# A change to a kernel

A Trainium2 kernel in raw Bass. Each change is traced through the code before it is run; then its result is given, and at the end why.

## The inputs

From the reference program:

~~~python
D_MODEL = 1024
BATCH = 1
SEQ = 512
DEPTH = 2
MLA_HEADS = 8
QK_NOPE_DIM = 64
QK_ROPE_DIM = 32
V_HEAD_DIM = 64
Q_LORA_RANK = 384
KV_LORA_RANK = 256
ROPE_THETA = 10000.0
Q_BLOCK = 128
MLA_WIDTH = MLA_HEADS * V_HEAD_DIM
POOL_WINDOWS = (2, 4, 8, 16)
POOL_GROUP_DIM = 64
POOL_WIDTH = len(POOL_WINDOWS) * POOL_GROUP_DIM
SG_HEADS = 4
SG_HEAD_DIM = 64
SG_WIDTH = SG_HEADS * SG_HEAD_DIM
SG_CHUNK = 128
D_MIX = MLA_WIDTH + POOL_WIDTH + SG_WIDTH
IN_COLS = Q_LORA_RANK + KV_LORA_RANK + QK_ROPE_DIM + POOL_WIDTH + 2 * SG_WIDTH
D_FF = -(-(8 * D_MODEL) // (3 * 256)) * 256
EPS = 1e-6
GRID_W = 64
CTX_LEN = 256
N_EVEN = (DEPTH + 1) // 2
N_ODD = DEPTH // 2
H_A = 4
DK_A = 128
DV_A = 128
H_B = 4
DK_B = 64
DV_B = 128
CONV_W = 3
CHUNK = 32
MIX_W = H_A * DV_A + H_B * DV_B
N_HEADS_C = 8
N_KV_C = 2
GROUP_C = N_HEADS_C // N_KV_C
HEAD_DIM = 128
AXIS_DIM = HEAD_DIM // 2
D_QKV_C = (N_HEADS_C + 2 * N_KV_C) * HEAD_DIM
D_FF_2 = ((8 * D_MODEL // 3 + 255) // 256) * 256
def setup_inputs(seed=0):
    out = dict(first_inputs(seed))
    for name, value in second_inputs(seed + 1).items():
        if name != "x":
            out[name + "_2"] = value
    return out
def setup_inputs(seed=0):
    import zlib
    import numpy as np
    out = dict(_drawn_inputs(seed))
    spreads = {}
    factors = {'q_norm': 8.0,
     'kv_norm': 6.834,
     'norm_g_2': 2.742,
     'hgrn_lb_2': 4.798,
     'ab_out_g_2': 8.0,
     'attn_qk_g_2': 8.0}
    for name, (base, spread) in spreads.items():
        noise = np.random.default_rng([zlib.crc32(name.encode()), seed]).standard_normal(out[name].shape)
        drawn = base * np.exp(spread * noise) if base else spread * noise
        out[name] = __import__('jax').numpy.asarray(drawn.astype(out[name].dtype))
    for name, factor in factors.items():
        out[name] = (out[name] * factor).astype(out[name].dtype)
    return out
~~~

## The kernel

This version passes the check below. Parts that the changes do not touch are left out, as marked.

~~~python
from contextlib import ExitStack, contextmanager
import numpy as np
import concourse.bass as bass
from concourse import mybir
F32 = mybir.dt.float32
F32R = mybir.dt.float32r
I32 = mybir.dt.int32
ALU = mybir.AluOpType
ACT = mybir.ActivationFunctionType
AX = mybir.AxisListType
P = 128
PICKED = 12
SIDE = 16
SHIFT = 0
T = 512
TC = 256
D = 1024
KD = D // P
DEPTH = 2
EPS = 1e-6
QL, KVL, ROPE, POOLW, SGW = 384, 256, 32, 256, 256
NH, NOPE, VD = 8, 64, 64
# ... lines 23 to 26 left out
FT = F // P
# ... lines 28 to 37 left out
    def did(self, engine, *names):
        self.n[engine] = self.n.get(engine, 0) + 1
        self.also(engine, *names)
        return 1
# ... lines 42 to 45 left out
    def at(self, engine, name, i=None):
        marks, bodies = self.known
        if not marks:
            return 1
        n, loop = marks[engine, name]
        if loop is None:
            return n
        body, times = bodies[engine, loop]
        return n + (times - 1 if i is None else i) * body
# ... lines 55 to 69 left out
    def turns(self, engine, handle, name, times, done=0):
# ... lines 71 to 78 left out
def tables():
    cols = {}
# ... lines 81 to 98 left out
    row, column = (t // 64).astype(np.float32), (t % 64).astype(np.float32)
# ... lines 100 to 112 left out
    same = s // CHUNK == q // CHUNK
# ... lines 114 to 117 left out
    place = np.zeros((P, 8, P))
# ... lines 119 to 128 left out
    at, parts = {}, []
    for name, a in cols.items():
        a = np.ascontiguousarray(a, np.float32)
        at[name] = (sum(x.shape[1] for x in parts), a.shape[1])
        parts.append(a)
    return np.concatenate(parts, axis=1), at
def build(nc, a, out, scratch, known):
    tally = Tally(known)
    did, at, now = tally.did, tally.at, tally.now
    ctx = ExitStack()
    with ctx:
        lowest = (nc.sbuf_base + 63) // 64 * 64
        top = nc.sbuf_base + nc.sbuf_bytes_remaining
        def size(shape):
            return 4 * int(np.prod(shape[1:]))
        def place(name, shape, dtype, offset):
            assert offset + size(shape) <= top, (name, offset, top)
            return nc.alloc_sbuf_tensor_at(name, list(shape), dtype, offset=offset)
        cursor = [lowest]
        def keep(name, shape, dtype=F32):
            t = place(name, shape, dtype, cursor[0])
            cursor[0] += (size(shape) + 31) // 32 * 32
            return t
        def lay(start, *wanted):
            made = []
            for name, shape, dtype in wanted:
                made.append(place(name, shape, dtype, start))
                start += (size(shape) + 63) // 64 * 64
            return (*made, start)
# ... lines 158 to 161 left out
        ncol, eps = keep("ncol", [P, 40]), keep("eps", [P, 1])
        WH1 = keep("WH1", [P, SLOT + SIDE], F32R)
        g_mix, g_ffn, g_final, rope_cols = keep("g_mix", [P, DEPTH, KD]), keep("g_ffn", [P, DEPTH, KD]), keep("g_final", [P, KD]), keep("rope_cols", [P, 4])
        WL0 = keep("WL0", [P, SLOT + SIDE], F32R)
        g_q, g_kv, g_pool = keep("g_q", [P, DEPTH, QL // P]), keep("g_kv", [P, DEPTH, KVL // P]), keep("g_pool", [P, DEPTH, 2])
        conv, g_ab = keep("conv", [P, 3, 4]), keep("g_ab", [P, KD])
        WL1 = keep("WL1", [P, SLOT + SIDE], F32R)
        cvec, squared_x, lbs, lbn = keep("cvec", [P, KD, 2]), keep("squared_x", [P, 2, 4]), keep("lbs", [P, 2, HA]), keep("lbn", [P, 2, HA])
        dec = keep("dec", [P, 2, 4])
        WH, WL = (WH0, WH1), (WL0, WL1)
        sq = keep("sq", [P, 2, T])
# ... lines 173 to 185 stand in the diff
        pool_edge, bsel, b_s, w_n, e = lay(arena, ("pool_edge", [P, 34], F32), ("bsel", [33, P], F32), ("b_s", [33, 2, P], F32), ("w_n", [P, 2, P], F32))
        assert e <= arena + size([P, 2, T])
# ... lines 188 to 194 left out
        vtok, _ = lay(end, ("vtok", [P, 4, NH * VD], F32))
        pm, pt0, send = lay(vend, ("pm", [P, 4, T], F32), ("pt0", [P, 4, T], F32))
        pt1, _ = lay(latents, ("pt1", [P, 4, T], F32))
        pt2, _ = lay(latents + size([P, 3, T]) * 2, ("pt2", [P, 4, T], F32))
        pt = (pt0, pt1, pt2)
        prow, vstage = lay(vend, ("prow", [P, 2, T + 2 * PAD], F32))
        pw, pd, vr, _ = lay(vstage, ("pw", [P, 2, T + 2 * PAD], F32), ("pd", [P, 2, T], F32), ("vr", [P, 16], F32))
        vsq, _ = lay(vstage, ("vsq", [P, 4 * SGW], F32))
        qT, kend = lay(send, ("qT", [P, NH, T], F32))
        kT, end1 = lay(kend, ("kT", [P, NH, T], F32))
        posi, posf, posn, _ = lay(send, ("posi", [P, T], I32), ("posf", [P, T], F32), ("posn", [P, T], F32))
        smx, _ = lay(end1, ("smx", [P, 4, 4], F32))
        FH, FL, silu, _ = lay(stage, ("FH", [P, QUARTERS[0], T], F32R), ("FL", [P, QUARTERS[0], T], F32R), ("silu", [P, 2, T], F32))
        w_s, w_sT, w_p, sgrow, _ = lay(stage + 76 * 1024, ("w_s", [P, 4, P], F32), ("w_sT", [P, 4, P], F32),
                                       ("w_p", [P, 2, P], F32), ("sgrow", [P, SGW], F32))
# ... lines 210 to 214 left out
        place_r, _ = lay(lasting2 - size([P, P]) - size([P, 8, P]), ("place_r", [P, 8, P], F32R))
        silu1, _ = lay(arena, ("silu1", [P, 2, T], F32))
        FH1, FL1, ctxend = lay(lasting2, ("FH1", [P, QUARTERS[0], T], F32R), ("FL1", [P, QUARTERS[0], T], F32R))
        cH, cL, ctxT1, _ = lay(lasting2, ("cH", [P, KD, TC], F32R), ("cL", [P, KD, TC], F32R), ("ctxT1", [P, KD, TC], F32))
        ctxin2, _ = lay(lasting2, ("ctxin2", [P, 2, D], F32))
        ctxin, _ = lay(stage + 76 * 1024, ("ctxin", [P, 2, D], F32))
# ... lines 221 to 305 left out
        gained, _ = lay(ctxend + 24 * 1024, ("gained", [P, 4, T], F32))
        ctxT, _ = lay(PT_.part, ("ctxT", [P, KD, TC], F32))
        ra_wk, rb_em, _ = lay(arena, ("ra_wk", [P, T], F32), ("rb_em", [P, T], F32))
# ... lines 309 to 319 left out
        j_y, j_tail = lay(j_end, ("j_y", [P, KD, T], F32))
        j_qH, _ = lay(j_end, ("j_qH", [P, NH, T], F32R))
        j_kH, c_kH, _ = lay(j_tail, ("j_kH", [P, 2, T], F32R), ("c_kH", [P, 2, TC], F32R))
        c_kL, _ = lay(arena, ("c_kL", [P, 2, TC], F32R))
        j_kL, _ = lay(lasting, ("j_kL", [P, 2, T], F32R))
        j_qL, _ = lay(lasting + size([P, 2, T]) + size([P, 4, 2 * P]), ("j_qL", [P, NH, T], F32R))
        five_rows = {"t": lay(PT_.five_at, ("t_five", [P, 5, T], F32))[0],
                     "m": lay(j_tail + size([P, 2, T]) + size([P, 2, TC]), ("m_five", [P, 5, T], F32))[0]}
        in_parts = lambda g: (j_qH[:, g, :], j_qL[:, g, :]) if g < NH else (j_kH[:, g - NH, :], j_kL[:, g - NH, :])
        PM = Pass("m", T, lasting + SHIFT)
        xin, _ = lay(latents, ("xin", [P, 4, D], F32))
        xtok, _ = lay(lasting + 28 * 1024 + SHIFT, ("xtok", [P, 4, D], F32))
        gdiag, _ = lay(arena, ("gdiag", [P, KD, P], F32))
        G = [ctx.enter_context(nc.psum_tensor(f"G{i}", [P, 512], F32)) for i in range(4)]
        pairs = [ctx.enter_context(nc.psum_tensor(name, [P, 1024], F32)) for name in ("SS", "MM")]
        S, M = ([pair[:, 512 * i:512 * i + 512] for i in range(2)] for pair in pairs)
        JOINT = [pair[:, T - TC:T + T] for pair in pairs]
# ... lines 337 to 342 stand in the diff
            return G[(i + 2) % 3]
        VALUES = (G[0], G[1], G[3], G[3])
        HALF_SLOTS = (rstd[:, 0:TC], sq[:, 0, 0:TC], sq[:, 0, TC:T], sq[:, 1, 0:TC], sq[:, 1, TC:T], rstd[:, TC:T], sq[:, 0, 0:TC], sq[:, 0, TC:T])
# ... lines 346 to 348 left out
        pe_done, act_done, dve_done = sem("pe_done"), sem("act_done"), sem("dve_done")
# ... lines 350 to 376 left out
        for name, n, cols in names:
# ... lines 378 to 395 left out
        for name, places in (("b0", (some, most, most, range(4))), ("t", (range(8),) * 3)):
# ... lines 397 to 399 left out
            flush[name, len(places) - 1] = (len(half_of) // 2 - 2, 2 if name == "b0" else 4)
# ... lines 401 to 406 left out
            return WH[c % 2][:, SIDE:SIDE + SLOT] if c in beside else WH[c % 2][:, 0:SLOT]
        def low(c):
# ... lines 409 to 415 stand in the diff
        block = ctx.enter_context(nc.Block())
        passes = {"c": (0, 0, 1), "t": (1, 0, 0), "k": (2, 1, 1), "m": (3, 1, 0)}
        def shift(p, part):
            _, l, v = passes[p]
            return lambda k: mod[:, l, part * KD + k, v:v + 1]
        UNITS = 4 * HA
        def unit(u):
            h, d, p = u // 4, u // 2 % 2, u % 2
            half = 1 - p if d else p
            return h, d, p, half, slice(half * TC, half * TC + TC)
        HEADS = (NH, NH + 1, *range(NH))
# ... lines 427 to 429 left out
        def _(sp):
# ... lines 431 to 480 left out
            def column(dst, src, loaded=consts_loaded):
                sp.dma_start(dst, src, allow_slow_non_contiguous=True).then_inc(loaded, 16)
            def small_operands_0():
                for l in range(DEPTH):
                    column(g_pool[:, l, :], a["pool_scale"][l].rearrange("(k p) -> p k", p=P), pooling_loaded)
                for l in range(DEPTH):
                    column(g_ffn[:, l, :], a["ffn_norm"][l].rearrange("(k p) -> p k", p=P))
                column(g_final[:, :], a["final_norm"].rearrange("(k p) -> p k", p=P))
                for v, name in enumerate(("c_2", "c_ctx_2")):
                    src = a[name][0] if name == "c_2" else a[name]
                    column(cvec[:, :, v:v + 1].rearrange("p k o -> p (k o)"), src.rearrange("(k p) -> p k", p=P))
# ... lines 492 to 499 stand in the diff
            def small_operands_2():
# ... lines 501 to 508 stand in the diff
                    column(conv[:, r, :], a["ab_conv_2"][0, r].rearrange("(k p) -> p k", p=P))
                column(g_ab[:, :], a["ab_out_g_2"][0].rearrange("(k p) -> p k", p=P))
                column(g_qk[:, :], a["attn_qk_g_2"][0].rearrange("r p -> p r"))
                column(gate_b[:, :], a["ab_gate_b_2"][0].rearrange("g h -> (g h)").rearrange("(p o) -> p o", o=1))
# ... lines 513 to 581 left out
        def _(pool):
            c0, n = a["at"]["ident"]
            pool.dma_start(ident[:, :], a["tables"][:, c0:c0 + n]).then_inc(early_loaded, 16)
            nc.gpsimd.memset(ones[:, :], 1.0).then_inc(pool_done, 1)
            nc.gpsimd.memset(eps[:, :], EPS).then_inc(pool_done, 1)
            def sides(l):
# ... lines 588 to 605 left out
                pool.dma_start(sgrow[:, :], a["sg_norm"][l:l + 1, :].broadcast_to([P, SGW])).then_inc(sides_loaded, 16)
# ... lines 607 to 615 left out
            pool.dma_start(posi[:, :], a["positions"][0:1, :].broadcast_to([P, T])).then_inc(turns_loaded, 16)
# ... lines 617 to 624 left out
            pool.wait_ge(pe_done, at("pe", "b1.att.scores"))
            pool.dma_start(ctxin[:, :, :], a["ctx_2"][0].rearrange("(t p) d -> p t d", p=P)).then_inc(ctx_loaded, 16)
            pool.wait_ge(pe_done, at("pe", f"b1.pv{NH // 2 - 1}"))
# ... lines 628 to 634 left out
            pool.wait_ge(pe_done, at("pe", "b1.dn.last"))
# ... lines 636 to 657 left out
        def _(act):
            def here():
                return now("act")
# ... lines 661 to 671 left out
            def square(n, k, src, fresh):
# ... lines 673 to 677 left out
                nc.scalar.activation(sq[:, k % 2, 0:src.shape[-1]], src, ACT.Square).then_inc(act_done, did("act", f"{n}.sq{k}"))
            stats_before = [None]
            def root(n, count, width, bank=M[0]):
                if n == "m.n1":
                    act.wait_ge(pe_done, at("pe", f"{n}.sq{KD - 1}"))
                    nc.scalar.activation(rstd[0:1, :], M[0][0:1, :], ACT.Copy).then_inc(act_done, did("act", f"{n}.row"))
# ... lines 684 to 691 stand in the diff
                nc.scalar.activation(ncol[:, 12:16], squared_x[:, int(n == "m"), :], ACT.Sqrt, bias=eps[:, 0:1], scale=1.0 / D)\
                    .then_inc(act_done, did("act", f"{n}.n2.root"))
                root_before[0] = f"{n}.n2.bc"
            root_before = [None]
            def added_square(n, k, src, fresh):
                fresh(k)
                if k == 0:
                    if stats_before[0]:
                        act.wait_ge(pe_done, at("pe", stats_before[0]))
                    dst = RUNNING[n][:, :] if n in RUNNING else rstd[:, 0:src.shape[-1]]
# ... lines 702 to 711 left out
            def rounded(n, K, H, free, cols=T, shift=None, k0=0, temp=ht, late=None, late_at=None, then=None):
                for k in range(k0, K):
# ... lines 714 to 718 left out
                    if shift:
                        nc.scalar.activation(H[:, k, 0:cols], scaled_rows(n, temp, k, cols), ACT.Identity, bias=shift(k)).then_inc(act_done, did("act", f"{n}.H{k}"))
# ... lines 721 to 746 left out
            def first_mixing(l):
# ... lines 748 to 798 left out
                nc.scalar.activation(vr[:, :], vr[:, :], ACT.Sqrt).then_inc(act_done, did("act", f"{n}.vr"))
# ... lines 800 to 813 left out
                for h in range(NH):
# ... lines 815 to 819 left out
                    nc.scalar.activation(kT[0:NOPE, h, :], G[(h // 2 + 3) % 4][r:r + 64, :], ACT.Copy, scale=MLA_SCALE).then_inc(act_done, did("act", f"{n}.kn{h}"))
# ... lines 821 to 1149 left out
            def latent_recurrence():
# ... lines 1151 to 1190 left out
                for u in range(UNITS + 2):
# ... lines 1192 to 1202 left out
                    if u == HA + 1:
                        act.wait_ge(dve_done, at("dve", "t.h.sums"))
                        nc.scalar.activation(ncol[:, 0:16], ncol[:, 0:16], ACT.Sqrt, bias=eps[:, 0:1], scale=1.0 / P)\
                            .then_inc(act_done, did("act", "t.h.root"))
# ... lines 1207 to 1222 left out
            def head_square(k):
# ... lines 1224 to 1226 left out
                nc.scalar.activation(rstd[:, :], PT_.qa[:, k, :], ACT.Square).then_inc(act_done, did("act", f"t.hs{k}"))
# ... lines 1228 to 1236 left out
            def row_root(h):
                act.wait_ge(act_done, here())
                nc.scalar.activation(ncol[:, 20:24], ncol[:, 16:20], ACT.Sqrt, bias=eps[:, 0:1], scale=1.0 / P).then_inc(act_done, did("act", f"t.hr{h}"))
# ... lines 1240 to 1251 left out
            def ended_square(k):
                if k == 0:
                    act.wait_ge(pe_done, at("pe", stats_before[0]))
                if k >= 6:
                    act.wait_ge(dve_done, at("dve", f"c.y2.ad{k - 5}"))
                act.wait_ge(dve_done, at("dve", f"c.down3.{k}"))
                nc.scalar.activation(HALF_SLOTS[k], PC.y2[:, k, :], ACT.Square).then_inc(act_done, did("act", f"c.y2.sq{k}"))
# ... lines 1259 to 1293 left out
            def projected(n, y, N, K, after=()):
                c = first[f"{n}.o"]
                for k in range(K):
                    act.wait_ge(pe_done, at("pe", f"{n}.o{k}"))
                    nc.scalar.activation(y[:, k, :], out_bank(n, k)[:, 0:N], ACT.Copy).then_inc(act_done, did("act", f"{n}.y{k}"))
                    if n != "c":
                        added_square(f"{n}.y1", k, y[:, k, :], lambda k: act.wait_ge(act_done, at("act", f"{n}.y{k}")))
                        if k == 0:
                            act.wait_ge(dve_done, at("dve", f"{n}.cols"))
                        if k >= 3:
                            act.wait_ge(dve_done, at("dve", f"{n}.y1.cad{k - 2}"))
                        nc.scalar.activation(five_rows[n][:, k % 2, :] if k else S[0][:, :], y[:, k, :], ACT.Square, scale=mcols[:, passes[n][0], 1, k:k + 1])\
                            .then_inc(act_done, did("act", f"{n}.y1.c{k}"))
# ... lines 1307 to 1311 left out
            def ended(n, y, N, which):
                if which == 1:
                    stats(f"{n}.y1", KD, None, None, N, k0=KD)
                else:
                    stats(f"{n}.y2", KD, lambda k: y[:, k, :], lambda k: act.wait_ge(dve_done, at("dve", f"{n}.down3.{k}")), N, k0=6)
# ... lines 1317 to 1320 left out
            def second_half(ps, x, between=iter(())):
# ... lines 1322 to 1324 left out
                feed_forward(n, ps.silu, N, between, (f"{n}.y2", lambda n, k: (ps.y2[:, k, :], lambda k: act.wait_ge(dve_done, at("dve", f"{n}.down3.{k}")))))
# ... lines 1326 to 1343 left out
            turned = lambda g: j_qc[:, g, :] if g < NH else j_kl[:, g - NH, :]
            def head(j):
# ... lines 1346 to 1349 left out
                nc.scalar.activation(turned(g), G[j % 4][:, :], ACT.Copy).then_inc(act_done, did("act", f"m.h{g}"))
            def head_squares(i, b):
                g = HEADS[2 * i + b]
                if i:
                    act.wait_ge(pe_done, at("pe", f"m.p{i - 1}.sum"))
# ... lines 1355 to 1357 left out
                nc.scalar.activation(sq[:, b, :], turned(g), ACT.Square).then_inc(act_done, did("act", f"m.nh{g}"))
            def head_high(g):
                act.wait_ge(dve_done, at("dve", f"m.rot{g}"))
                nc.scalar.activation(in_parts(g)[0], turned(g), ACT.Copy).then_inc(act_done, did("act", f"m.gH{g}"))
            for g in range(2):
                act.wait_ge(dve_done, at("dve", f"k.kn{g}"))
                nc.scalar.activation(c_kH[:, g, :], kc[:, g, :], ACT.Copy).then_inc(act_done, did("act", f"m.cH{g}"))
# ... lines 1365 to 1371 stand in the diff
                    head_squares(i, b)
                if i >= 2:
# ... lines 1374 to 1384 stand in the diff
                head_high(HEADS[NH - 4 + b])
            for k in range(4):
# ... lines 1387 to 1389 left out
            stats_before[0] = f"m.p{NH // 2}.sum"
# ... lines 1391 to 1411 left out
        def _(dve):
            V = nc.vector
            def here():
                return now("dve")
            def mean(n, cols=T):
                added_sums(n, cols)
                roots(n, cols)
                dve.wait_ge(pe_done, at("pe", f"{n}.bc"))
# ... lines 1420 to 1423 left out
            def added_sum(n, k, cols=T):
                if k:
# ... lines 1426 to 1428 left out
                    V.tensor_tensor(rstd[:, 0:cols], rstd[:, 0:cols], sq[:, k % 2, 0:cols], ALU.add).then_inc(dve_done, did("dve", f"{n}.ad{k}"))
            def roots(n, cols=T):
# ... lines 1431 to 1436 stand in the diff
            def normed(*what):
                for _ in norming(*what):
# ... lines 1439 to 1464 left out
            def modulation(c):
# ... lines 1466 to 1468 left out
                if h % 2 == 0 and h >= 4:
                    dve.wait_ge(pe_done, at("pe", f"ada.sum{h // 2 - 2}"))
# ... lines 1471 to 1484 left out
            def modulated_rows(p):
                dve.wait_ge(pe_done, at("pe", f"ada.sum{p}"))
                V.tensor_copy(acc[:, 0, 0, 0:2 * P], M[1][:, 0:2 * P]).then_inc(dve_done, did("dve", f"ada.rows{p}"))
            def modulated(p):
# ... lines 1489 to 1499 stand in the diff
                    for j in range(count):
                        t = first_tile[q] + j
# ... lines 1502 to 1537 left out
            def first_mixing(l):
# ... lines 1539 to 1541 left out
                else:
                    dve.wait_ge(act_done, at("act", "b0.n1.root"))
                    V.reciprocal(ncol[:, 0:4], rstd[:, 4:8]).then_inc(dve_done, did("dve", "b0.n1.rec"))
                    dve.wait_ge(act_done, at("act", "x.3"))
                    dve.wait_ge(pe_done, at("pe", "b0.n1.bc"))
                dve.wait_ge(gains_loaded, 16 * DEPTH)
# ... lines 1548 to 1605 left out
                V.reciprocal(vr[:, :], vr[:, :]).then_inc(dve_done, did("dve", f"{n}.vrec"))
                dve.wait_ge(act_done, at("act", f"{n}.vr"))
                v3 = vg[:, :, :].rearrange("p c (g m) -> p (c g) m", m=64)
                V.tensor_tensor(v3, v3, vr[:, :].unsqueeze(2).broadcast_to([P, 16, 64]), ALU.mult).then_inc(dve_done, did("dve", f"{n}.vn0"))
# ... lines 1610 to 1666 left out
            def bounds_low():
                dve.wait_ge(consts_loaded, 16 * CONSTS)
# ... lines 1669 to 1674 left out
            def bounds_high():
# ... lines 1676 to 1680 left out
                V.reciprocal(lbs[:, :, :], lbs[:, :, :]).then_inc(dve_done, did("dve", "lb.r"))
                dve.wait_ge(dve_done, here())
                V.tensor_tensor(lb[:, :, :], lbe[:, :, 0, :], lbs[:, :, :], ALU.mult).then_inc(dve_done, did("dve", "lb"))
# ... lines 1684 to 1692 stand in the diff
                dve.wait_ge(turns_loaded, 16 * TURNS)
                r = slice(64, 128)
# ... lines 1695 to 1711 left out
            def scaled(n, s):
                dve.wait_ge(act_done, at("act", f"{n}.exp{s}"))
                V.reciprocal(smx[:, s % 4, 3:4], smx[:, s % 4, 2:3]).then_inc(dve_done, did("dve", f"{n}.rs{s}"))
# ... lines 1715 to 1736 left out
            def context_columns():
# ... lines 1738 to 1749 left out
                dve.wait_ge(pe_done, at("pe", "c.n1.bc"))
# ... lines 1751 to 1756 left out
                dve.wait_ge(pe_done, at("pe", "b1.n2.bc"))
# ... lines 1758 to 1789 left out
                own(V.tensor_copy(place_r[:, :, :].rearrange("p a b -> p (a b)"), place_[:, :, :].rearrange("p a b -> p (a b)")), "place")
# ... lines 1791 to 2216 left out
            def latent_recurrence():
# ... lines 2218 to 2355 left out
                for s in range(UNITS + 2):
# ... lines 2357 to 2370 left out
                    if s == HA + 2:
                        dve.wait_ge(act_done, at("act", "t.h.root"))
# ... lines 2373 to 2403 left out
            def turned_head(h):
                gate = PT_.gb[:, h, :]
                dve.wait_ge(pe_done, at("pe", f"t.turned{h}"))
# ... lines 2407 to 2412 left out
            def ended_sum(k):
                dve.wait_ge(act_done, at("act", f"c.y2.sq{k}"))
                if k > 1:
                    dve.wait_ge(dve_done, at("dve", f"c.y2.ad{k - 1}"))
                V.tensor_tensor(HALF_SLOTS[0], HALF_SLOTS[0], HALF_SLOTS[k], ALU.add).then_inc(dve_done, did("dve", f"c.y2.ad{k}"))
            def key_values():
# ... lines 2419 to 2426 left out
                dve.wait_ge(pe_done, at("pe", "c.y2.bc"))
# ... lines 2428 to 2437 left out
                dve.wait_ge(pe_done, at("pe", "k.n1.bc"))
# ... lines 2439 to 2442 left out
                dve.wait_ge(act_done, at("act", "k.nk.root"))
                dve.wait_ge(dve_done, here())
                V.reciprocal(ncol[:, 0:4], M[0][:, 0:4]).then_inc(dve_done, did("dve", "k.nk.rec"))
                yield
                dve.wait_ge(pe_done, at("pe", "k.nk.bc"))
# ... lines 2448 to 2450 left out
            dve.wait_ge(pe_done, at("pe", "t.n1.bc"))
            dve.wait_ge(act_done, at("act", "ctx.5"))
            normed("t.n1", KD, lambda k: xT[:, k, :], gain("t", 0), hH, hL, T, shift("t", 0))
            latent_columns()
            recurrence = latent_recurrence()
# ... lines 2456 to 2461 stand in the diff
            normed("m.n1", KD, lambda k: xT[:, k, :], gain("m", 0), hH, hL, T, shift("m", 0))
            dve.wait_ge(axial_loaded, 16 * 3)
            turned = lambda g: j_qc[:, g, :] if g < NH else j_kl[:, g - NH, :]
            def turn(i):
                for b, bank in enumerate((M[1], S[0])):
                    g = HEADS[2 * i + b]
                    dve.wait_ge(pe_done, at("pe", f"m.swap{g}"))
                    dve.wait_ge(dve_done, here())
                    t = turned(g)
# ... lines 2471 to 2473 left out
                for b in range(2):
                    g = HEADS[2 * i + b]
                    V.tensor_tensor(turned(g), turned(g), ht[:, b, :], ALU.add).then_inc(dve_done, did("dve", f"m.rot{g}"))
            def head_low(g):
# ... lines 2478 to 2480 left out
                V.tensor_tensor(low, turned(g), high.bitcast(F32), ALU.subtract).then_inc(dve_done, did("dve", f"m.gL{g}"))
# ... lines 2482 to 2484 left out
            for i in range(NH // 2 + 1):
                if i >= 2 and i < NH // 2:
                    for b in range(2):
# ... lines 2488 to 2494 stand in the diff
                    g = HEADS[2 * i + b]
                    gq = g_qk[:, 0:1] if g < NH else g_qk[:, 1:2]
                    dve.wait_ge(pe_done, at("pe", f"m.nb{g}"))
                    V.scalar_tensor_tensor(turned(g), turned(g), gq, S[b][:, :], ALU.mult, ALU.mult).then_inc(dve_done, did("dve", f"m.hn{g}"))
            for b in range(2):
                head_low(HEADS[NH - 4 + b])
            turn(NH // 2)
            for s in range(4 * NH + 4):
# ... lines 2503 to 2517 left out
                if 1 <= s <= 4 * NH:
# ... lines 2519 to 2521 left out
                    V.reciprocal(col[:, 7:8], col[:, 4:5]).then_inc(dve_done, did("dve", f"m.rs_{q}"))
# ... lines 2523 to 2526 left out
            def last_gains():
                for k in range(KD):
                    yield
                    V.tensor_scalar(gdiag[:, k, :], ident[:, :], gain("m", 3)(k), None, ALU.mult).then_inc(dve_done, did("dve", f"gdiag{k}"))
            second_half(PM, xT, "m", j_y, last_gains())
        @block.tensor
        def _(pe):
# ... lines 2534 to 2540 left out
            def streamed(c, groups, joint=False):
# ... lines 2542 to 2548 left out
                for i, (dst, K, view, X, mark) in enumerate(groups):
                    for k in range(K):
                        last = mm(dst, view(low(c), k), X(k)[0], start=False, stop=(k == K - 1 and not (joint and i == 0)))
                    last.then_inc(pe_done, did("pe", mark))
            def opening(n, K, groups, joint=False):
# ... lines 2554 to 2556 left out
                for k in order:
                    came(n, k)
                    for i, (dst, left, right, mark) in enumerate(groups):
# ... lines 2560 to 2562 left out
                        if k == K - 1:
                            last.then_inc(pe_done, did("pe", mark))
# ... lines 2565 to 2580 left out
            AWAKE = {"b0.n1", "b0.n2", "b1.n1", "t.y1", "t.n2", "t.y2", "m.n1", "m.y1", "m.n2", "m.y2"}
            def keep_busy(n, times):
                if n in AWAKE:
                    if n == "t.n1":
# ... lines 2585 to 2601 stand in the diff
                for t in range(cols // P):
                    last = mm(M[0][:, t:t + 1], sq[:, (K - 1) % 2, t * P:t * P + P], ones[:, 0:1], start=False, stop=(t == cols // P - 1))
                last.then_inc(pe_done, did("pe", f"{n}.sum"))
            ROWS = {"m.n1"}
            def row_sums(n, k):
                pe.wait_ge(act_done, at("act", f"{n}.sq{k}"))
                mm(M[0][0:1, :], ones[:, 0:1], sq[:, k % 2, :], start=(k == 0), stop=(k == KD - 1)).then_inc(pe_done, did("pe", f"{n}.sq{k}"))
            def row_columns(n):
# ... lines 2610 to 2612 left out
                last.then_inc(pe_done, did("pe", f"{n}.sum"))
# ... lines 2614 to 2620 left out
            def feature_sums(n, K, cols=T):
# ... lines 2622 to 2631 left out
                else:
                    column_sums(n, K, cols, M[0], 0, lambda k: f"{n}.sq{k}")
                    tally.also("pe", f"{n}.sum")
                stats_before[0] = f"{n}.rec"
# ... lines 2636 to 2642 stand in the diff
                return last
            def stats(n, K, cols=T):
                feature_sums(n, K, cols)
# ... lines 2646 to 2652 left out
            def sums(p):
# ... lines 2654 to 2664 left out
                last.then_inc(pe_done, did("pe", f"ada.sum{p}"))
            def turned_sums(p):
# ... lines 2667 to 2669 left out
                last.then_inc(pe_done, did("pe", f"ada.turned{p}"))
            def feed_forward(n, N=T, FH=FH, FL=FL, freed=(), between=iter(())):
# ... lines 2672 to 2678 left out
                for q, count in enumerate(QUARTERS):
# ... lines 2680 to 2696 left out
                    for k in range(0, KD, 2):
# ... lines 2698 to 2700 left out
                        b0 = (2 * (FT % 2) + k) % 4 if count == 4 else k % 4
# ... lines 2702 to 2721 left out
            def lowered(c, outs, count, X, lows, joint=False):
# ... lines 2723 to 2733 left out
                for i, (dst, cols, o, mark) in enumerate(outs):
                    for k in range(count):
                        last = mm(dst, part(low(c), k, cols, o), X(k)[0], start=False, stop=(k == count - 1 and not (joint and i == 0)))
                    last.then_inc(pe_done, did("pe", mark))
# ... lines 2738 to 3010 left out
            def context_recurrence():
# ... lines 3012 to 3080 left out
                def rows_b(z):
                    h, d = divmod(z, 2)
                    m, to_all, half = f"c.B{h}{d}", place_r[:, 4 * d + h, :], slice(64 * (h % 2), 64 * (h % 2) + 64)
# ... lines 3084 to 3313 left out
            def spread_head(k):
                pe.wait_ge(dve_done, at("dve", "t.h.rec"))
                pe.wait_ge(dve_done, at("dve", SCORE_READERS[SCORE_READERS.index(f"t.h{k}") - 1]))
                to_all(S[1][:, :], 4 * k).then_inc(pe_done, did("pe", f"t.hb{k}"))
            def turned_head(h):
# ... lines 3319 to 3322 left out
                last.then_inc(pe_done, did("pe", f"t.turned{h}"))
            def head_sum(k, read):
# ... lines 3325 to 3327 left out
                for t in range(4):
                    o = HEAD_COLS + 4 * k + t
                    last = mm(S[0][:, o:o + 1], rstd[:, t * P:t * P + P], ones[:, 0:1], start=True, stop=True)
                last.then_inc(pe_done, did("pe", f"t.hs{k}"))
            def gate_product():
                pe.wait_ge(act_done, at("act", "t.bg"))
                mm(S[0][:, :], gates[0:16, :], PT_.bg[0:16, :], start=True, stop=True).then_inc(pe_done, did("pe", "t.gates"))
# ... lines 3335 to 3343 stand in the diff
                    yield
# ... lines 3345 to 3351 stand in the diff
                yield
                spread_roots("k.n1", TC)
# ... lines 3354 to 3373 left out
                last.then_inc(pe_done, did("pe", "k.nk.sum"))
                stats_before[0] = "k.nk.rec"
                yield
                pe.wait_ge(dve_done, at("dve", "k.nk.rec"))
                to_all(M[1][:, :], 0).then_inc(pe_done, did("pe", "k.nk.bc"))
# ... lines 3379 to 3382 left out
            def last_out(n, c):
                k, view = KD - 1, blocks(2 * P)(1)
                for q in range(KD):
                    for j, (x, y) in enumerate(((WH, hH), (WH, hL), (WL, hH))):
                        last = mm(out_bank(n, k)[:, :], view(x[c % 2], q), y[:, q, :], start=(q == 0 and j == 0), stop=(q == KD - 1 and j == 2))
                    if q == KD - 2:
                        if stats_before[0]:
                            pe.wait_ge(dve_done, at("dve", stats_before[0]))
                        pe.wait_ge(dve_done, at("dve", f"{n}.y1.cad{KD - 2}"))
# ... lines 3392 to 3395 left out
            def fresh_columns(n):
                keep_busy(f"{n}.y1", 4)
                pe.wait_ge(act_done, at("act", f"{n}.y1.sq{KD - 1}"))
                column_of(M[0], 0, sq[:, (KD - 1) % 2, :], False, True).then_inc(pe_done, did("pe", f"{n}.y1.sum"))
                pe.wait_ge(dve_done, at("dve", f"{n}.y1.b{KD - 1}"))
                column_of(S[1], 0, five_rows[n][:, 4, :], False, False)
                pe.wait_ge(act_done, at("act", f"{n}.y1.c{KD - 1}"))
                column_of(S[1], 4, five_rows[n][:, (KD - 1) % 2, :], False, True).then_inc(pe_done, did("pe", f"{n}.y1.sums"))
                pe.wait_ge(dve_done, at("dve", f"{n}.y1.rec"))
                to_all(M[1][:, :], 0).then_inc(pe_done, did("pe", f"{n}.y1.bc"))
                keep_busy(f"{n}.n2", 8)
                pe.wait_ge(dve_done, at("dve", f"{n}.n2.rec"))
                to_all(S[0][:, :], 8).then_inc(pe_done, did("pe", f"{n}.n2.bc"))
                stats_before[0] = f"{n}.n2.rec"
            def project_out(n, N, after=()):
# ... lines 3411 to 3415 left out
                for k in range(2, KD):
# ... lines 3417 to 3421 left out
                    if k >= 4:
                        pe.wait_ge(act_done, at("act", f"{n}.y{k - 4}"))
                        if n != "c":
                            pe.wait_ge(dve_done, at("dve", f"{n}.y1.b{k - 4}"))
# ... lines 3426 to 3443 left out
            def final_sums():
# ... lines 3445 to 3453 left out
                last.then_inc(pe_done, did("pe", "fin.sum"))
            def final_spread():
                pe.wait_ge(dve_done, at("dve", "t.n1.rec"))
                to_all(M[0][:, :], 0).then_inc(pe_done, did("pe", "fin.bc"))
                to_all(M[1][:, :], 4).then_inc(pe_done, did("pe", "t.n1.bc"))
# ... lines 3459 to 3470 left out
            turned = lambda g: j_qc[:, g, :] if g < NH else j_kl[:, g - NH, :]
            def head_sums(i):
# ... lines 3473 to 3480 stand in the diff
                pe.wait_ge(dve_done, at("dve", f"m.p{i}.rec"))
# ... lines 3482 to 3488 stand in the diff
                for b, bank in enumerate((M[1], S[0])):
                    g = HEADS[2 * i + b]
                    mm(bank[:, :], swap2[:, :], turned(g), start=True, stop=True).then_inc(pe_done, did("pe", f"m.swap{g}"))
            opening("m.n1", KD, [(G[b][:, :], weights_of(c, blocks(2 * P)(b)), features(hH, hL), f"m.h{HEADS[b]}") for b in range(2)])
# ... lines 3493 to 3495 left out
            for i in range(1, last_pair + 1):
                chunk(c + i)
                for b in range(2):
                    j = 2 * i + b
                    if j >= 4:
                        pe.wait_ge(act_done, at("act", f"m.h{HEADS[j - 4]}"))
                    three(G[j % 4][:, :], KD, weights_of(c + i, blocks(2 * P)(b)), features(hH, hL)).then_inc(pe_done, did("pe", f"m.h{HEADS[j]}"))
# ... lines 3503 to 3510 left out
            for k in range(4):
                pe.wait_ge(act_done, at("act", f"m.h{HEADS[6 + k]}"))
# ... lines 3513 to 3549 left out
            for s in range(steps + 2):
                if s < steps:
                    h, i = divmod(s, 4)
                    g = h // 4
                    if s == 0:
                        pe.wait_ge(dve_done, at("dve", f"m.rs{HEADS[NH + 1]}"))
# ... lines 3556 to 3599 left out
            pe.wait_ge(dve_done, at("dve", "m.y2.rec"))
# ... lines 3601 to 3609 left out
    table, at = tables()
# ... lines 3611 to 3620 left out
    _, known = program(({}, {}))
# ... lines 3622 to 3624 left out
~~~

## The check

Each version is built for the chip and then run in the instruction-level simulator with its race detector on. The run must end, and the outputs must be finite and agree with the reference within bounds. A version can fail by a data race, a semaphore race, a deadlock, NaN or inf, wrong values, a read of memory that it has not written, or a refusal by the build. The simulator fills memory that was never written with NaN and refuses most reads of bytes that still belong to an earlier tile.

## Change 1, to the kernel above

~~~diff
--- before.py
+++ after.py
@@ -173,13 +173,14 @@
         ht = keep("ht", [P, 2, T])
         rstd = keep("rstd", [P, T])
         ident, ones = keep("ident", [P, P]), keep("ones", [P, P])
-        mod, ada_b = keep("mod", [P, DEPTH, 6 * KD, 2]), keep("ada_b", [P, DEPTH, 6 * KD, 2])
+        mod, ada_b = keep("mod", [P, DEPTH, 6 * KD, 2]), keep("ada_b", [P, DEPTH, 6 * KD])
         g_n = keep("g_n", [P, DEPTH, 4, KD])
         mcols = keep("mcols", [P, 4, 4, KD])
         lbe, lb, lb1 = keep("lbe", [P, 2, 3, HA]), keep("lb", [P, 2, HA]), keep("lb1", [P, 2, HA])
         g_qk, gate_b = keep("g_qk", [P, 2]), keep("gate_b", [16, 1])
         mlast = keep("mlast", [64, 1])
-        pick = keep("pick", [P, PICKED + 31])
+        nrow = keep("nrow", [P, P])
+        pick = place("pick", [P, PICKED + 31], F32, cursor[0])
         mids, steps = keep("mids", [P, 2, T // CHUNK + 2]), keep("steps", [P, 4, TC // CHUNK])
         arena = (cursor[0] + 127) // 256 * 256 + 128
         trig, stage = lay(arena + size([P, 2, T]), ("trig", [P, T], F32))
@@ -337,6 +338,8 @@
         IN_BANKS = {"b0.n1", "b0.n2", "b1.n1", "t.n1", "t.n2", "m.n1", "m.n2"}
         def scaled_rows(n, temp, k, cols):
             return (S[1], M[0])[k % 2][:, 0:cols] if n in IN_BANKS else temp[:, k % 2, 0:cols]
+        IN_ROWS = {*(f"b{l}.{i}" for l in range(DEPTH) for i in ("nq", "nkv", "n2")), "b1.n1", "c.n1", "c.y1", "c.n2", "c.y2", "k.n1", "t.y2"}
+        head_rows, _ = lay(j_tail + size([P, 2, T]) + size([P, 2, TC]), ("head_rows", [P, 2 * P], F32))
         SCORES = (*S, *M)
         RUNNING = {"t.y1": M[1], "m.y1": M[1]}
         def turned_bank(i):
@@ -409,7 +412,7 @@
             return WL[c % 2][:, SIDE:SIDE + SLOT] if c in beside else WL[c % 2][:, 0:SLOT]
         def slot(c, k, cols):
             return lambda t: t[c % 2][:, 0:k * cols].rearrange("p (k m) -> p k m", k=k)
-        CONSTS = DEPTH + 1 + 2 + 6 * DEPTH + 6 + 3 + 3
+        CONSTS = DEPTH + 1 + 2 + 5 * DEPTH + 6 + 3 + 3
         TURNS = 2 + 2 * DEPTH
         POOLING = 1 + DEPTH
         SIDES = 4 + 1 + 2 + 1
@@ -492,8 +495,7 @@
             def small_operands_1():
                 c0, n = a["at"]["pool_edge"]
                 sp.dma_start(pool_edge[:, :], a["tables"][:, c0:c0 + n]).then_inc(pooling_loaded, 16)
-                for v in range(2):
-                    column(ada_b[:, 0, :, v], a["ada_b_2"][0].rearrange("(k p) -> p k", p=P))
+                column(ada_b[:, 0, :], a["ada_b_2"][0].rearrange("(k p) -> p k", p=P))
                 for d in range(2):
                     for r in range(3):
                         column(lbe[:, d, r, :], a["hgrn_lb_2"][d, r].rearrange("(k p) -> p k", p=P))
@@ -501,8 +503,7 @@
                 for r in range(4):
                     column(g_n[:, 0, r, :], a["norm_g_2"][0, r].rearrange("(k p) -> p k", p=P))
             def small_operands_3():
-                for v in range(2):
-                    column(ada_b[:, 1, :, v], a["ada_b_2"][1].rearrange("(k p) -> p k", p=P))
+                column(ada_b[:, 1, :], a["ada_b_2"][1].rearrange("(k p) -> p k", p=P))
                 for r in range(4):
                     column(g_n[:, 1, r, :], a["norm_g_2"][1, r].rearrange("(k p) -> p k", p=P))
                 for r in range(3):
@@ -684,8 +685,12 @@
                 act.wait_ge(pe_done, at("pe", f"{n}.sum"))
                 if root_before[0]:
                     act.wait_ge(pe_done, at("pe", root_before[0]))
-                result = ncol[:, 12:12 + count] if n == "m.n1" else bank[:, 0:count]
-                nc.scalar.activation(result, bank[:, 0:count], ACT.Sqrt, bias=eps[:, 0:1], scale=1.0 / width).then_inc(act_done, did("act", f"{n}.root"))
+                if n in IN_ROWS:
+                    r = slice(0, 32 * count)
+                    nc.scalar.activation(bank[r, 0:P], bank[r, 0:P], ACT.Sqrt, bias=eps[r, 0:1], scale=1.0 / width).then_inc(act_done, did("act", f"{n}.root"))
+                else:
+                    result = ncol[:, 12:12 + count] if n == "m.n1" else bank[:, 0:count]
+                    nc.scalar.activation(result, bank[:, 0:count], ACT.Sqrt, bias=eps[:, 0:1], scale=1.0 / width).then_inc(act_done, did("act", f"{n}.root"))
                 root_before[0] = f"{n}.bc"
             def root_of_fresh(n):
                 act.wait_ge(dve_done, at("dve", f"{n}.n2.var"))
@@ -1365,7 +1370,7 @@
             for i in range(NH // 2):
                 head(2 * i)
                 if i:
-                    root(f"m.p{i - 1}", 8, P)
+                    root(f"m.p{i - 1}", 2 * P, P)
                 head(2 * i + 1)
                 hi(c + 2 + i)
                 for b in range(2):
@@ -1374,11 +1379,11 @@
                     for b in range(2):
                         head_high(HEADS[2 * (i - 2) + b])
             head(NH)
-            root(f"m.p{NH // 2 - 1}", 8, P)
+            root(f"m.p{NH // 2 - 1}", 2 * P, P)
             head_squares(NH // 2, 0)
             head(NH + 1)
             head_squares(NH // 2, 1)
-            root(f"m.p{NH // 2}", 8, P)
+            root(f"m.p{NH // 2}", 2 * P, P)
             nc.scalar.activation(jcol[:, 3, 7:8], ident[:, 0:1], ACT.Exp).then_inc(act_done, did("act", "m.exps"))
             hi(c + 2 + NH // 2)
             for b in range(2):
@@ -1431,6 +1436,10 @@
                 dve.wait_ge(act_done, at("act", f"{n}.root"))
                 if here():
                     dve.wait_ge(dve_done, here())
+                if n in IN_ROWS:
+                    r = slice(0, 32 * (cols // P))
+                    V.reciprocal(nrow[r, :], M[0][r, 0:P]).then_inc(dve_done, did("dve", f"{n}.rec"))
+                    return
                 V.reciprocal(ncol[:, 0:cols // P], ncol[:, 12:16] if n == "m.n1" else M[0][:, 0:cols // P]).then_inc(dve_done, did("dve", f"{n}.rec"))
                 if n == "m.n1":
                     V.tensor_copy(squared_x[:, 1, :], M[0][:, 0:4]).then_inc(dve_done, did("dve", "m.n1.kept"))
@@ -1489,11 +1498,12 @@
                 l = piece(p)[0]
                 pe_name = f"ada.turned{p}"
                 dve.wait_ge(pe_done, at("pe", pe_name))
-                by_block = lambda t: t[:, l, :, :].rearrange("p (b h c) v -> p c v h b", h=2, c=2)
+                by_block = mod[:, l, :, :].rearrange("p (b h c) v -> p c v h b", h=2, c=2)
+                bias = ada_b[:, l, :].rearrange("p (b h c) -> p c h b", h=2, c=2)
                 for c in range(2):
                     turned = S[1][:, c * P:c * P + P].rearrange("p (v h b) -> p v h b", v=2, h=2)
                     for v in range(2):
-                        V.tensor_tensor(by_block(mod)[:, c, v], turned[:, v, :, 0:PICKED], by_block(ada_b)[:, c, v], ALU.add)\
+                        V.tensor_tensor(by_block[:, c, v], turned[:, v, :, 0:PICKED], bias[:, c], ALU.add)\
                             .then_inc(dve_done, did("dve", f"ada.mod{l}"))
             def feed_forward(n, total, N=T, FH=FH, FL=FL, silu=silu, fresh=False, between=iter(()), last=None):
                 for q, count in enumerate(QUARTERS):
@@ -1684,9 +1694,11 @@
                 dve.wait_ge(dve_done, here())
                 V.tensor_scalar(lb1[:, :, :], lb[:, :, :], -1.0, 1.0, ALU.mult, ALU.add).then_inc(dve_done, did("dve", "lb1"))
                 V.tensor_scalar(lbn[:, :, :], lb[:, :, :], -1.0, None, ALU.add).then_inc(dve_done, did("dve", "lbn"))
-            V.memset(pick[:, :], 0.0).then_inc(dve_done, did("dve", "pick.0"))
-            dve.wait_ge(dve_done, here())
-            V.memset(pick[:, PICKED - 1:PICKED], 1.0).then_inc(dve_done, did("dve", "pick"))
+            def pattern(n):
+                V.memset(pick[:, :], 0.0).then_inc(dve_done, did("dve", f"{n}.pick.0"))
+                dve.wait_ge(dve_done, here())
+                V.memset(pick[:, PICKED - 1:PICKED], 1.0).then_inc(dve_done, did("dve", f"{n}.pick"))
+            pattern("b0")
             def turning():
                 TURN = 2 * np.pi
                 HIGH = 6.28125
@@ -2456,6 +2468,7 @@
             next(recurrence)
             context_feed_forward(recurrence)
             latent_heads()
+            pattern("t")
             second_half(PT_, xT, "t", PT_.y, key_values())
             columns("m", range(4))
             mean("m.n1")
@@ -2488,7 +2501,7 @@
                         head_low(HEADS[2 * (i - 2) + b])
                 dve.wait_ge(act_done, at("act", f"m.p{i}.root"))
                 dve.wait_ge(dve_done, here())
-                V.reciprocal(ncol[:, 0:8], M[0][:, 0:8]).then_inc(dve_done, did("dve", f"m.p{i}.rec"))
+                V.reciprocal(head_rows[:, :], M[0][:, 0:2 * P]).then_inc(dve_done, did("dve", f"m.p{i}.rec"))
                 if i:
                     turn(i - 1)
                 for b in range(2):
@@ -2585,17 +2598,33 @@
                         pe.wait_ge(act_done, at("act", "ctx.7"))
                     for _ in range(times):
                         mm(S[0][:, 0:P], ident[:, :], ident[:, :], start=True, stop=True)
+            def rows_added(bank, o, rows, cols, start, stop):
+                for g in range(cols // P):
+                    last = mm(bank[32 * g:32 * g + 32, o:o + P], ones[:, 0:32], rows[:, g * P:g * P + P], start=start, stop=stop)
+                return last
+            def rows_to_all(dst, rows, o=0):
+                for g in range(dst.shape[-1] // P):
+                    last = mm(dst[:, g * P:g * P + P], ones[32 * g:32 * g + 1, 0:P], rows[32 * g:32 * g + 1, o:o + P], start=True, stop=True)
+                return last
             def column_sums(n, K, cols, bank, col, mark):
                 for k in range(K):
                     if k:
                         keep_busy(n, 1)
                     pe.wait_ge(act_done, at("act", mark(k)))
+                    if n in IN_ROWS:
+                        rows_added(bank, 0, sq[:, k % 2, :], cols, k == 0, k == K - 1).then_inc(pe_done, did("pe", mark(k)))
+                        continue
                     for t in range(cols // P):
                         last = mm(bank[:, col + t:col + t + 1], sq[:, k % 2 if K > 1 else col // (cols // P) % 2, t * P:t * P + P], ones[:, 0:1],
                                   start=(k == 0 and t == 0), stop=(k == K - 1 and t == cols // P - 1))
                     last.then_inc(pe_done, did("pe", mark(k)))
             def added_columns(n, K, cols=T):
                 pe.wait_ge(dve_done, at("dve", f"{n}.ad{K - 2}"))
+                if n in IN_ROWS:
+                    rows_added(M[0], 0, rstd, cols, True, False)
+                    pe.wait_ge(act_done, at("act", f"{n}.sq{K - 1}"))
+                    rows_added(M[0], 0, sq[:, (K - 1) % 2, :], cols, False, True).then_inc(pe_done, did("pe", f"{n}.sum"))
+                    return
                 for t in range(cols // P):
                     mm(M[0][:, t:t + 1], rstd[:, t * P:t * P + P], ones[:, 0:1], start=(t == 0), stop=False)
                 pe.wait_ge(act_done, at("act", f"{n}.sq{K - 1}"))
@@ -2636,7 +2665,7 @@
             def spread_roots(n, cols=T):
                 keep_busy(n, 2)
                 pe.wait_ge(dve_done, at("dve", f"{n}.rec"))
-                to_all(M[1][:, 0:cols], 0).then_inc(pe_done, did("pe", f"{n}.bc"))
+                (rows_to_all(M[1][:, 0:cols], nrow) if n in IN_ROWS else to_all(M[1][:, 0:cols], 0)).then_inc(pe_done, did("pe", f"{n}.bc"))
             def to_all(dst, col):
                 for t in range(dst.shape[-1] // P):
                     last = mm(dst[:, t * P:t * P + P], ncol[:, col + t:col + t + 1].broadcast_to([P, P]), ident[:, :], start=True, stop=True)
@@ -3335,9 +3364,7 @@
             def ended_columns():
                 pe.wait_ge(dve_done, at("dve", stats_before[0]))
                 pe.wait_ge(dve_done, at("dve", f"c.y2.ad{KD - 1}"))
-                for t in range(TC // P):
-                    last = mm(M[0][:, t:t + 1], HALF_SLOTS[0][:, t * P:t * P + P], ones[:, 0:1], start=True, stop=True)
-                last.then_inc(pe_done, did("pe", "c.y2.sum"))
+                rows_added(M[0], 0, HALF_SLOTS[0], TC, True, True).then_inc(pe_done, did("pe", "c.y2.sum"))
                 stats_before[0] = "c.y2.rec"
             def key_values():
                 for _ in range(2):
@@ -3345,7 +3372,7 @@
                 ended_columns()
                 yield
                 pe.wait_ge(dve_done, at("dve", "c.y2.rec"))
-                to_all(S[0][:, 0:TC], 0).then_inc(pe_done, did("pe", "c.y2.bc"))
+                rows_to_all(S[0][:, 0:TC], nrow).then_inc(pe_done, did("pe", "c.y2.bc"))
                 for _ in range(first_unit[3] - 2):
                     yield
                 feature_sums("k.n1", KD, TC)
@@ -3473,8 +3500,7 @@
                 pe.wait_ge(dve_done, at("dve", stats_before[0]))
                 for b in range(2):
                     pe.wait_ge(act_done, at("act", f"m.nh{HEADS[2 * i + b]}"))
-                    for t in range(4):
-                        last = mm(M[0][:, 4 * b + t:4 * b + t + 1], sq[:, b, t * P:t * P + P], ones[:, 0:1], start=True, stop=True)
+                    last = rows_added(M[0], b * P, sq[:, b, :], T, True, True)
                 last.then_inc(pe_done, did("pe", f"m.p{i}.sum"))
                 stats_before[0] = f"m.p{i}.rec"
             def head_roots(i):
@@ -3482,7 +3508,7 @@
                 if i:
                     pe.wait_ge(dve_done, at("dve", f"m.rs{HEADS[2 * i - 1]}"))
                 for b in range(2):
-                    to_all(S[b][:, :], 4 * b).then_inc(pe_done, did("pe", f"m.nb{HEADS[2 * i + b]}"))
+                    rows_to_all(S[b][:, :], head_rows, b * P).then_inc(pe_done, did("pe", f"m.nb{HEADS[2 * i + b]}"))
                 tally.also("pe", f"m.p{i}.bc")
             def swap(i):
                 pe.wait_ge(dve_done, at("dve", f"m.hn{HEADS[2 * i + 1]}"))
~~~

### Trace

1. The diff, hunk by hunk.
- `ada_b` shrinks to `[P, DEPTH, 6 * KD]`.
- New `nrow` `[P, P]` is kept. `pick` is placed at `cursor[0]` without advancing the cursor.
- New set `IN_ROWS`. New `head_rows` `[P, 256]` at `j_tail + size([P, 2, T]) + size([P, 2, TC])`.
- `CONSTS` goes from `6 * DEPTH` to `5 * DEPTH`.
- Two hunks each load `ada_b` with one DMA instead of two.
- ACT `root`: a row form on `bank[0:32*count, 0:P]`.
- Two hunks: the `m.p` roots take `count = 2 * P`.
- DVE `roots`: reciprocal of `M[0][r, 0:P]` into `nrow`.
- DVE `modulated`: a new `bias` view.
- The `pick` memsets become `pattern(n)`, called for "b0" and again for "t".
- DVE `m.p{i}.rec` writes `head_rows` from `M[0][:, 0:256]`.
- PE: new `rows_added` and `rows_to_all`, used in `column_sums`, `added_columns`, `spread_roots`, `ended_columns`, `key_values`, `head_sums` and `head_roots`. Banks `M[0]`, `M[1]`, `S[0]`, `S[1]`.

2. `CONSTS`. Old: 2+1+2+12+6+3+3 = 29. New: 27. Two `column` DMAs on `consts_loaded` are removed, one per layer. The wait `16 * CONSTS` = 432 agrees with 27 DMAs.

3. The `bias` view. 6·KD = 48 = b·2·2, so b = 12 = `PICKED`. `bias[:, c]` is `[P, 2, 12]`, the shape of `turned[:, v, :, 0:PICKED]`. Both old `v` copies held the same data, so the sums are unchanged.

4. Where `pick` lands. `pick` is 43·4 = 172 bytes. `mids = keep("mids", ...)` is placed next, at the same `cursor[0]`. With CHUNK = 32, `mids` is 2·18·4 = 144 bytes, already a multiple of 32. So `pick` covers all of `mids` and the first 28 bytes of `steps`.
- The second call `pattern("t")` rewrites `pick` after `latent_heads()`, once the recurrences have been emitted on DVE.
- Are the memsets ordered after other engines' uses of `mids` and `steps`? `pattern` has no wait before its first memset. The writers and readers of `mids` and `steps`, and the PE lines that read `pick`, are left out.
- The mark `pick` is renamed to `b0.pick` and `t.pick`. No hunk changes a wait on it, so no line looks it up by name, or the lookup would have had to change. This overlap cannot be decided from the printed lines.

5. Space. `ada_b` gives back 384 bytes, `pick` 192, and `nrow` takes 512, a net change of −64 bytes. Nothing grows, though `arena` may move down by 256.

6. `head_rows` against `five_rows["m"]`. Both start at the same offset. `head_rows` is written at `m.p{i}.rec` and last read by PE at `m.nb`, which DVE waits on before `m.hn{g}`. `five_rows["m"]` is written in `projected` after `pe_done` reaches `m.o{k}`, later on the PE queue than `m.nb`. For trip i ≥ 1, DVE's write of `head_rows` follows its own wait on `m.nb` of trip i−1, which orders write after read.

7. `rows_added` with cols = 512. Trips g = 0..3:
- `lhsT = ones[:, 0:32]` is `[128, 32]` and `rhs` is `[128, 128]`.
- The outputs are `M[0][0:32]`, `[32:64]`, `[64:96]` and `[96:128]`, columns `o:o+128`.
- These are column tiles of one bank. The Trainium skill, "PSUM — Partial Sum Buffer", states that different column tiles may use one bank at once and that `first_mm` clears bits only in the quadrants written. Each g starts its own quadrant, so the accumulation over k holds.
- In `head_sums`, b = 1 starts again in the same quadrants at columns 128:256. That clears bits but not data, and nothing accumulates on b = 0 afterwards.

8. Readers of the row form. ACT `root` with count = 4 reads and writes `M[0][0:128, 0:128]`, all written in step 7. With TC, count = 2 gives partitions 0:64, matching g = 0, 1. For `m.p`, `bank[:, 0:256]` was written by b = 0 and 1. DVE writes `nrow[r]` after waiting on `{n}.root`, and ACT's `root` waits on `root_before`, the earlier `.bc`, so PE has finished reading `nrow`. `spread_roots` waits on `{n}.rec` before it reads.

9. `rows_to_all(M[1][:, 0:512], nrow)`. Trips:
- g = 0: `ones[0:1, 0:128]`, `nrow[0:1, 0:128]`, out `M[1][:, 0:128]`.
- g = 1: operands start at partition 32, out columns 128:256.
- g = 2: partition 64, columns 256:384.
- g = 3: partition 96, columns 384:512.
The values are right: row 32g holds the factor for tokens 128g..128g+127. The contraction is K = 1, and the operands start at 0, 32, 64 and 96.

10. Which tile of the array does each matmul use? The Trainium skill, "TensorE: Matmul & The Clock Gate", states that the row of the tile position follows the start partition of `lhsT` and `rhs`, at 0/32/64/96, and that small-K matmuls in distinct row groups run concurrently, starting a few nanoseconds apart. The starts are therefore legal, and the four matmuls are four different row tiles.

11. Where do they write? `M[1]` is `pair[:, 512:1024]`, 512 fp32 columns, exactly one 2 KiB bank. Each matmul writes all 128 partitions, so all four share every quadrant of that bank. The Trainium skill, "PSUM — Partial Sum Buffer", states that different row tiles cannot access one bank at the same time, that software must synchronise them, and that such writes raise the collision error at four or more fp32 columns. Each write here is 128 columns wide.

12. Does any line separate them? The loop in `rows_to_all` has no wait, and only `last` carries `.then_inc`. Matmuls start and complete in program order, which does not stop them from overlapping. The body of `mm` is left out, but it receives no mark and returns only the instruction. The old `to_all` used full 128-partition operands, all at row 0, so this hazard is new. The suspicion stays open and leads to a bank conflict between g = 0 and g = 1.

13. First occurrence. `IN_ROWS` contains `b0.nq`, the first row-form statistic in layer 0, spread through `spread_roots` into `M[1]`. The same pattern recurs at `c.y2.bc` in `S[0][:, 0:256]` with two row tiles, and at `m.nb` in `S[0]` and `S[1]`.

14. Forecast. The operands, counts and values check out, and no printed line points to a refusal by the build. The unguarded row-tile writes of `rows_to_all` into one PSUM bank appear on every schedule, first at the spread of `b0.nq` into `M[1]`. The overlap of `pick` with `mids` and `steps` is only a possible fault, rests on lines left out, and would most likely also show as unordered accesses. The expected failure is a PSUM bank conflict reported as a data race.

Verdict before the run: it fails with a data race (chance of passing: 14 in 100).

### Result

The version failed with a data race.

~~~text
PsumBankConflict: PSUM bank conflict (core 0): PE WRITE(MM) and the earlier PE WRITE(MM) both use PSUM bank 7, partitions 0-31, and nothing orders them: the earlier instruction is PE instruction #267 and engine PE is only synchronized with PE instructions through #234. PSUM collision: two Tensor Engine matmuls from different row tiles (stationary operands at SBUF partitions 0 and 32, tiling mode 32x128) write the same PSUM bank quadrant (partitions 0-127 and 0-127) without ordering. The PE array runs different row tiles of one tiling mode concurrently; on trn2 this is NRT error 1004 (PSUM_COLLISION) at 4 or more fp32 columns per matmul and silently wrong sums at 1-2 columns.
Prior Instruction I-13252 :  PE Matmult wait:S[dve_done]>=47 out=[dt.float32@MM_set+512:[[1024, 128], [1, 128]]] in=[dt.float32@nrow_89_set:[[128, 1], [1, 128]], dt.float32@ones_78_set:[[128, 1], [1, 128]]] start_tensor_calc=True stop_tensor_calc=True tile_size=(32, 128) tile_position=(0, 0) 
Current Instruction I-13253 :  PE Matmult out=[dt.float32@MM_set+640:[[1024, 128], [1, 128]]] in=[dt.float32@nrow_89_set+4096:[[128, 1], [1, 128]], dt.float32@ones_78_set+4096:[[128, 1], [1, 128]]] start_tensor_calc=True stop_tensor_calc=True tile_size=(32, 128) tile_position=(32, 0) 
~~~

## Trying a fix

Steps 10 to 12 found this fault: in `rows_to_all`, matmuls I-13252 and I-13253 (stationary partitions 0 and 32) write bank 7 unordered. The repair must give all groups one row tile; `ident` columns select row `32 * g` from partition 0, covering all callers.

~~~diff
--- before.py
+++ after.py
@@ -2604,6 +2604,7 @@
                 return last
             def rows_to_all(dst, rows, o=0):
+                R = 32 * (dst.shape[-1] // P)
                 for g in range(dst.shape[-1] // P):
-                    last = mm(dst[:, g * P:g * P + P], ones[32 * g:32 * g + 1, 0:P], rows[32 * g:32 * g + 1, o:o + P], start=True, stop=True)
+                    last = mm(dst[:, g * P:g * P + P], ident[0:R, 32 * g:32 * g + 1].broadcast_to([R, P]), rows[0:R, o:o + P], start=True, stop=True)
                 return last
             def column_sums(n, K, cols, bank, col, mark):
~~~

Every matmul of one call now starts at partition 0 with the same height, 128 or 64 rows, so no two row tiles meet in a bank. Only rows that the reciprocal wrote are read, and the zeros of `ident` remove the other groups. No space or count changes. The remaining risk is a hidden fault: `pick` over `mids` and `steps`, or `head_rows` over a left-out tile. Passing is more likely than not. Chance of passing: 70 in 100.

The patched version passed the check.

The run confirms the cause: with every matmul of a call in one row tile, no conflict is reported. The patched version was not run on a chip. The patch cures the fault at all printed callers and keeps the row layout; it gives up the one-row contraction and the overlap of row tiles. The forecast's "Only rows that the reciprocal wrote are read" rests on left-out lines for `c.y2.rec`. The sentence "The repair must give all groups one row tile" is too strong: a wait for the earlier matmul's completion between two groups would order their writes too.

## Why change 1 failed

The rule is the one of steps 10 and 11: different row tiles of one tiling mode run concurrently, so software must order their writes to one bank quadrant. Before the change, `to_all` was protected because its operands spanned all 128 partitions from partition 0, so its matmuls shared one row tile. A chip would be harmed (not run): each write is 128 columns wide, and status 1004 is raised from 4 columns.

The trace in hindsight. Steps 11 and 12 decided it.

Step 4 is false in "144 bytes, already a multiple of 32": 144 rounds up to 160, so `pick` (172 bytes) covers "the first 28 bytes of `steps`" only as 12 bytes. That step also took CHUNK = 32 from the reference, the kernel's definition being left out.

The patched version keeps `pick` over `mids` and `steps`, and `head_rows` where step 6 found it, and the check reported neither. The lines that order the uses of `pick`, `mids` and `steps` are left out, so the printed code alone does not show why that overlap is safe. The column-tile writes of step 7 also stand in the patched version without a report. Step 13's `b0.nq` rested on left-out lines; the message confirms `M[1]` and `nrow` only.

To carry over. When a change slices matmul operands to start at different SBUF partitions (0, 32, 64, 96), check whether any two of those matmuls with different starts write the same PSUM bank quadrant with no wait that orders them. Disjoint columns and program order do not separate different row tiles of one tiling mode.
